# A change to a kernel

A Trainium2 kernel in raw Bass. Each change is traced through the code before it is run; then its result is given, and at the end why.

## The inputs

From the reference program:

~~~python
D_MODEL = 1024
BATCH = 1
SEQ = 256
DEPTH = 1
NSA_HEADS = 8
NSA_KV_GROUPS = 2
NSA_HEAD_DIM = 64
NSA_HEADS_PER_GROUP = NSA_HEADS // NSA_KV_GROUPS
NSA_WIDTH = NSA_HEADS * NSA_HEAD_DIM
NSA_KV_WIDTH = NSA_KV_GROUPS * NSA_HEAD_DIM
CMP_LEN = 32
CMP_STRIDE = 16
SLC_LEN = 64
SLC_TOPN = 16
WINDOW = 512
Q_BLOCK = 128
ROPE_THETA = 500000.0
ROPE_DIM = NSA_HEAD_DIM // 4
HG_HEADS = 4
HG_KEY_DIM = 128
HG_VAL_DIM = 128
HG_WIDTH = HG_HEADS * HG_VAL_DIM
HG_CHUNK = 64
N_GROUPS = 4
EXPERTS_PER_GROUP = 8
N_EXPERTS = N_GROUPS * EXPERTS_PER_GROUP
TOP_K_IN_GROUP = 2
D_FF_EXPERT = 512
RMS_EPS = 1e-6
NEG_INF = -1e30
FORCE_SCORE = 1e4
IN_SPLITS = [NSA_WIDTH, 6 * NSA_KV_WIDTH, 3 * NSA_HEADS,
             HG_HEADS * HG_KEY_DIM, HG_HEADS * HG_KEY_DIM, HG_WIDTH, HG_WIDTH, 2 * D_MODEL]
IN_COLS = sum(IN_SPLITS)
D_MIX = D_MODEL
D_ATTN = D_MIX // 2
D_SSM = D_MIX - D_ATTN
ATTN_HEADS = 4
ATTN_QK_DIM = D_ATTN // (2 * ATTN_HEADS)
ATTN_V_DIM = D_ATTN // ATTN_HEADS
def setup_inputs(seed=0):
    out = dict(first_inputs(seed))
    for name, value in second_inputs(seed + 1).items():
        if name != "x":
            out[name + "_2"] = value
    return out
def setup_inputs(seed=0):
    import zlib
    import numpy as np
    out = dict(_drawn_inputs(seed))
    spreads = {}
    factors = {'attn_norm': 4.212,
     'cmp_pos': 3.187,
     'hg_norm': 3.736,
     'b_grp': 8.0,
     'b_rtr': 7.124,
     'final_norm': 4.387,
     'b_ada_2': 3.291,
     'norm1_g_2': 8.0,
     'lq1_2': 6.937,
     'lk1_2': 5.326,
     'lk2_2': 5.032,
     'subln_g_2': 64.0,
     'ssm_a_re_2': 64.0,
     'ssm_a_im_2': 43.472,
     'ssm_log_dt_2': 47.2,
     'ssm_b_re_2': 58.976,
     'ssm_b_im_2': 64.0,
     'ssm_c_re_2': 54.888,
     'ssm_c_im_2': 53.912,
     'b_glu_2': 177.66,
     'norm2_g_2': 19.895,
     'b_router_2': 49.611,
     'b1_2': 33.774,
     'b2_2': 200.0,
     'final_g_2': 175.103,
     'ffn_norm': 2.928}
    for name, (base, spread) in spreads.items():
        noise = np.random.default_rng([zlib.crc32(name.encode()), seed]).standard_normal(out[name].shape)
        drawn = base * np.exp(spread * noise) if base else spread * noise
        out[name] = jnp.asarray(drawn.astype(out[name].dtype))
    for name, factor in factors.items():
        out[name] = (out[name] * factor).astype(out[name].dtype)
    return out
~~~

## The kernel

This version passes the check below. Parts that the changes do not touch are left out, as marked.

~~~python
import numpy as np
import concourse.bass as bass
from concourse import mybir
from contextlib import ExitStack
F32 = mybir.dt.float32
I32 = mybir.dt.int32
ALU = mybir.AluOpType
ACT = mybir.ActivationFunctionType
AX = mybir.AxisListType
T, D = 256, 1024
NT = T // 128
KC = D // 128
# ... lines 13 to 20 left out
RING = 6
UNIT = 4096
LEVELS = 7
WIDTHS = [("ident", 128), ("ones", 128), ("iota", 64), ("fours", 34), ("before", 128), ("causal", 128),
# ... lines 25 to 27 left out
          ("lvl", LEVELS * 128), ("tie32", 1024)]
CO = {}
NCST = 0
for _n, _w in WIDTHS:
    CO[_n] = (NCST, _w)
    NCST += _w
def constants():
    c = np.zeros((128, NCST), np.float32)
    def put(name, a):
        o, w = CO[name]
# ... lines 38 to 46 left out
    for l in range(LEVELS):
        half, blk = 1 << l, 2 << l
        s_, t_ = p[:, None], p[None, :]
        lv.append((s_ // blk == t_ // blk) & (s_ % blk < half) & (t_ % blk >= half))
    put("lvl", np.stack(lv, 1).reshape(128, -1))
# ... lines 52 to 71 left out
def bass_block_pair(nc, A, out):
    top = ExitStack()
    with top:
# ... lines 75 to 78 left out
        LASTING = {"units_used", "gain_in", "v_chain"} | {f"ring_ready{j}" for j in range(RING)}
# ... lines 80 to 82 left out
            return sems[name]
        def finished():
            return [n for n in sems if n not in LASTING]
        def clear(g, names):
            for n in names:
                g.sem_clear(sems[n])
        def retire(names):
            for n in names:
                cleared.append(sems.pop(n))
        CS = sbuf(top, "CS", [128, CO["lvl"][0]])
        ring = sbuf(top, "ring", [128, RING, UNIT])
        X = sbuf(top, "X", [128, NT, D])
        hn = sbuf(top, "hn", [128, NT, KC, 128])
        hT = sbuf(top, "hT", [128, KC, T])
        grow = sbuf(top, "grow", [128, D])
        st = sbuf(top, "st", [128, 8])
        junk = sbuf(top, "junk", [128, D])
        ps = top.enter_context(nc.psum_tensor("ps", [128, 8, 512], F32))
        def K(name, parts=128):
            o, w = CO[name]
            return CS[0:parts, o:o + w]
        ident = K("ident")
        ring_ready = [S(f"ring_ready{j}") for j in range(RING)]
        units_used = S("units_used")
        units = []
        def cols(w, c0, c1):
            return [(w[0].rearrange("(p t) n -> p t n", t=KC)[:, :, c0:c1], KC, c1 - c0)]
        def rows(w, t0, t1, nt):
            n = w.shape[-1]
# ... lines 112 to 119 stand in the diff
            if w == "Bh0":
                K_BR_HG = len(units)
                units += rows(A["w_br_hg"], 0, 4, 4)
            elif w not in FILL:
                continue
            elif w[0] == "A":
                PLACE[w] = len(units)
                units += cols(A["w_ada_2"], 512 * int(w[1:]), 512 * (int(w[1:]) + 1))
            elif int(w[1:]) % 2 == 0:
# ... lines 129 to 134 stand in the diff
        units += rows(A["w_br_nsa"], 0, 4, 4)
        K_OUT = len(units)
        units += rows(A["w_out"], 0, 4, 8) + rows(A["w_out"], 4, 8, 8)
        K_MOE1 = len(units)
        units += [None] * (3 * NE)
        K_IN2 = len(units)
        units += cols(A["w_in_2"], 1536, 2048) + [None]
        for j in range(3):
            units += cols(A["w_in_2"], 512 * j, 512 * (j + 1))
        K_GLU = len(units)
        units += rows(A["w_glu_2"], 0, 4, 4)
        K_OUT2 = len(units)
        units += rows(A["w_out_2"], 0, 4, 8) + [None] + rows(A["w_out_2"], 4, 8, 8)
        K_SCRATCH = (K_IN2 + 1, K_OUT2 + 1)
        K_MOE2 = len(units)
        units += [None] * (6 * NE)
        def load_unit(sp, k):
            if k >= RING:
                sp.wait_ge(units_used, k - RING + 1)
            if k in K_SCRATCH:
                if k >= RING:
                    sp.wait_ge(ring_ready[k % RING], 16 * (k // RING))
                sp.sem_inc(ring_ready[k % RING], 16)
                return
            if K_MOE1 <= k < K_IN2:
                src, dst = moe1_src(0, k - K_MOE1), moe1_dst(k)
            elif k >= K_MOE2:
                src, dst = moe2_src(0, k - K_MOE2), moe2_dst(k)
            else:
                src, n, w = units[k]
                dst = ring[:, k % RING, 0:n * w].rearrange("p (t n) -> p t n", t=n)
            sp.dma_start(dst, src).then_inc(ring_ready[k % RING], 16)
        def unit_arrived(pe, k):
            pe.wait_ge(ring_ready[k % RING], 16 * (k // RING + 1))
        def unit(k):
            n, w = units[k][1:]
            return ring[:, k % RING, 0:n * w].rearrange("p (t n) -> p t n", t=n)
# ... lines 172 to 175 left out
        def moe1_dst(k):
            return ring[:, k % RING, :].rearrange("p (a c) -> p a c", a=2)
        def moe2_dst(k):
            return ring[:, k % RING, :]
# ... lines 180 to 244 left out
        lvl = sbuf(p1, "lvl", [128, LEVELS * 128])
# ... lines 246 to 287 left out
        s_short, s_lvl = S("short_vectors_in"), S("level_masks_in")
        s_c, s_ca, s_cw = S("cond_in"), S("cond_activated"), S("cond_wide")
        s_cst, s_x, s_grow, s_wc = S("consts_in"), S("x_in"), S("gain_in"), S("cmp_weights_in")
        s_proj, s_pev, s_gate = S("proj_done"), S("proj_kept"), S("gates_ready")
# ... lines 292 to 302 left out
            "hg_out", "hg_squares", "hg_variance", "hg_root", "hg_normed", "hg_gated", "hg_outT", "hg_outT_kept", "hg_bound"))
        b_h, b_hm, b_m, b_mx, b_t, b_tk, b_o, b_x = (S(n) for n in (
            "hg_branch", "hg_branch_gated", "nsa_branch", "mixed", "mixedT", "mixedT_kept", "out_proj", "x1"))
        DEST = [hfT, hqT, (qkv, 0, 512), (qkv, 512, 1024), (qkv, 1024, C_HQ), (hgi, 0, 512), (hgg, 0, 512),
                (mrg, 1024, 1536), (mrg, 1536, 2048), (mrg, 0, 512), (mrg, 512, 1024)]
        STEPS = [(i, ty) for i in range(NT) for ty in range(2)]
        def bc(ap, shape):
            return ap.to_broadcast(shape)
        def follow(steps, order=ORDER):
            for word in order.split():
                name, n = word.rstrip("0123456789"), word.lstrip("ABCDEFGHIJKLMNOPQRSTUVWXYZabcdefghijklmnopqrstuvwxyz")
                if name in steps:
                    steps[name](int(n)) if n else steps[name]()
        def rope(eng, link, t1, t2, cos, sin, shape, tmp):
            n = int(np.prod(shape[1:]))
            names = "abcd"[:len(shape) - 1]
            pat = "p (" + " ".join(names) + ") -> p " + " ".join(names)
            kw = dict(zip(names, shape[1:]))
            b = [tmp[0:shape[0], j * n:(j + 1) * n].rearrange(pat, **kw) for j in range(4)]
            link(eng.tensor_tensor(b[0], t1, cos, ALU.mult))
            link(eng.tensor_tensor(b[1], t2, sin, ALU.mult))
            link(eng.tensor_tensor(b[2], t2, cos, ALU.mult))
            link(eng.tensor_tensor(b[3], t1, sin, ALU.mult))
            link(eng.tensor_tensor(t1, b[0], b[1], ALU.subtract))
            return eng.tensor_tensor(t2, b[2], b[3], ALU.add)
        with nc.Block() as block:
            @block.sync
            def _(sp):
                sp.dma_start(X[:], A["x"][0].rearrange("(i q) d -> q i d", i=NT)).then_inc(s_x, 16)
                sp.dma_start(pos2[:, 0:64], A["cmp_pos"][0]).then_inc(s_short, 16)
# ... lines 333 to 343 stand in the diff
                link = chain(g, "g_chain")
                ng = nc.gpsimd
                g.wait_ge(s_ca, 1)
                ng.tensor_copy(cwide[:], bc(cv[:].rearrange("p (t c) -> p t c", c=1), [128, KC, 32])).then_inc(s_cw, 1)
                g.wait_ge(s_cst, 16)
                g.wait_ge(s_pev, kept("F9"))
                for i in range(NT):
                    cos = K("cos")[:, i * 8:i * 8 + 8].rearrange("p (a c) -> p a c", a=1)
                    sin = K("sin")[:, i * 8:i * 8 + 8].rearrange("p (a c) -> p a c", a=1)
                    q = qkv[:, i, 0:512].rearrange("p (h d) -> p h d", h=8)
                    link(rope(ng, link, q[:, :, 0:8], q[:, :, 8:16], bc(cos, [128, 8, 8]), bc(sin, [128, 8, 8]), [128, 8, 8], rtmp))
                    for c in (768, 1024):
                        k = qkv[:, i, c:c + 128].rearrange("p (h d) -> p h d", h=2)
                        link(rope(ng, link, k[:, :, 0:8], k[:, :, 8:16], bc(cos, [128, 2, 8]), bc(sin, [128, 2, 8]), [128, 2, 8], rtmp))
                for i in range(NT):
                    for ty in range(2):
                        src = qkv[:, i, 768 + 256 * ty:768 + 256 * ty + 128].rearrange("p (g a d) -> p g a d", g=2, a=1)
                        link(ng.tensor_copy(kdup[:, i, 2 * ty:2 * ty + 2], bc(src, [128, 2, 2, 64])))
                    src = qkv[:, i, 512:768].rearrange("p (k g d) -> p g k d", k=2, g=2)
                    link(ng.tensor_copy(kvc[:, i].rearrange("p g (k d) -> p g k d", k=2), src))
                ng.memset(hnf, 0.0).then_inc(s_rope, 1)
            @block.vector
            def _(v):
                link = chain(v, "v_chain")
                nv = nc.vector
                v.wait_ge(s_x, 16)
                v.wait_ge(s_grow, 16)
                n0.dve(v, link)
                def exponents(L):
# ... lines 373 to 378 left out
                def Hpre():
                    v.wait_ge(s_lvl, 16)
# ... lines 381 to 384 left out
                    v.wait_ge(s_pev, kept("F1"))
# ... lines 386 to 394 left out
                def H(n):
                    if n <= LEVELS:
# ... lines 397 to 401 left out
                        v.wait_ge(s_pev, kept("F3"))
# ... lines 403 to 414 left out
                    m = ident if n == 0 else lvl[:, (n - 1) * 128:n * 128]
# ... lines 416 to 427 left out
                def Ho():
# ... lines 429 to 437 left out
                def Hgate():
# ... lines 439 to 441 left out
                def Nkv():
# ... lines 443 to 450 left out
                def Ncmp():
# ... lines 452 to 459 left out
                def Nsc():
# ... lines 461 to 486 left out
                def M(n):
                    i, ty = STEPS[n]
# ... lines 489 to 497 left out
                        ins = nv.tensor_copy(P8[:, :, 0:128], src[:, :, 0:128])
                    link(ins)
                    m8, w8 = wts[:, 32:40], wts[:, 48:56]
                    link(nv.tensor_reduce(m8, P8, AX.X, ALU.max))
                    nv.tensor_scalar(wts[:, 40:48], m8, -0.125, None, ALU.mult).then_inc(s_mx, 1)
                    v.wait_ge(s_exp, n + 1)
                    link(nv.reciprocal(w8, w8))
                    gate = qkv[:, i, C_GATE:C_HQ].rearrange("p (a s b) -> p s a b", s=2, b=3)[:, :, :, 1 + ty]
                    link(nv.tensor_tensor(w8.rearrange("p (s a) -> p s a", s=2), w8.rearrange("p (s a) -> p s a", s=2), gate, ALU.mult))
                    nv.tensor_tensor(P8, P8, bc(w8.rearrange("p (h n) -> p h n", n=1), [128, 8, nk]), ALU.mult).then_inc(s_p, 1)
                def Bh(i):
                    v.wait_ge(b_h, i + 1)
                    v.wait_ge(s_gate, 2)
                    nv.tensor_tensor(mrg[:, i, D:], mrg[:, i, D:], ps[:, 6:8, :].rearrange("p b c -> p (b c)"), ALU.mult).then_inc(b_hm, 1)
                def Bn():
                    v.wait_ge(s_gate, 3)
                    v.wait_ge(b_hm, 2)
                    for i in range(NT):
                        v.wait_ge(b_m, i + 1)
                        link(nv.tensor_tensor(mrg[:, i, 0:D], mrg[:, i, 0:D], ps[:, 4 + 2 * i:6 + 2 * i, :].rearrange("p b c -> p (b c)"), ALU.mult))
                        nv.tensor_tensor(mrg[:, i, 0:D], mrg[:, i, 0:D], mrg[:, i, D:2 * D], ALU.add).then_inc(b_mx, 1)
                    v.wait_ge(s_x, 32)
                    for i in range(NT):
                        v.wait_ge(b_o, i + 1)
                        nv.tensor_tensor(X[:, i, :], X[:, i, :], ps[:, 4 + 2 * i:6 + 2 * i, :].rearrange("p b c -> p (b c)"),
                                         ALU.add).then_inc(b_x, 1)
                follow(dict(Hpre=Hpre, H=H, Ho=Ho, Hgate=Hgate, Nkv=Nkv, Ncmp=Ncmp, Nsc=Nsc, M=M, Bh=Bh, Bn=Bn))
            @block.scalar
            def _(a):
                na = nc.scalar
# ... lines 528 to 534 stand in the diff
                def Ada(j):
# ... lines 536 to 546 stand in the diff
                    src, dst = ps[:, 6 + m % 2, :], DEST[u]
                    if type(dst) is tuple:
                        ins = na.activation(dst[0][:, h, dst[1]:dst[2]], src[:, 0:dst[2] - dst[1]], ACT.Copy)
                    else:
# ... lines 551 to 557 stand in the diff
                    a.wait_ge(h_lb, 1)
                    na.activation(lb, lb, ACT.Sigmoid).then_inc(h_lb, 1)
                    a.wait_ge(h_f, 1)
                    na.activation(hf, hf, ACT.Ln).then_inc(h_ln, 1)
                    a.wait_ge(h_d, 1)
                    na.activation(Dl, Dl, ACT.Exp).then_inc(h_e, 1)
                def H(n):
                    if n < LEVELS:
                        a.wait_ge(h_d, n + 2)
                        na.activation(Dl, Dl, ACT.Exp).then_inc(h_e, 1)
                def Ho():
                    a.wait_ge(h_qk, LEVELS + 1)
                    for i in range(NT):
                        a.wait_ge(h_o, i + 1)
                        na.activation(osq[:, i], ps[:, i, :], ACT.Square).then_inc(h_sq, 1)
                    a.wait_ge(h_v, 1)
                    na.activation(hst[:, 8:16], hst[:, 8:16], ACT.Sqrt).then_inc(h_r, 1)
                def Gate():
                    a.wait_ge(s_pev, kept("F13"))
                    na.activation(qkv[:, :, C_GATE:C_HQ], qkv[:, :, C_GATE:C_HQ], ACT.Sigmoid)
                    na.activation(hgg[:], hgg[:], ACT.Silu).then_inc(s_gate, 1)
                def SigH():
                    a.wait_ge(s_pev, kept("F17"))
                    na.activation(mrg[:, :, D:], mrg[:, :, D:], ACT.Sigmoid).then_inc(s_gate, 1)
                def SigN():
                    a.wait_ge(s_pev, kept("F21"))
                    na.activation(mrg[:, :, 0:D], mrg[:, :, 0:D], ACT.Sigmoid).then_inc(s_gate, 1)
                def Nqk():
                    a.wait_ge(s_tq, 1)
                    for b in range(4):
                        dst = [qT[:, 0:2], qT[:, 2:4], kT[:, 0:2], kT[:, 2:4]][b]
                        na.activation(dst, ps[:, 2 + b, :].rearrange("p (a q) -> p a q", a=2), ACT.Copy).then_inc(s_tqk, 1)
                def Nkv():
                    a.wait_ge(s_tv, 1)
                    na.activation(kvT[:], ps[:, 2, :].rearrange("p (a q) -> p a q", a=2), ACT.Copy).then_inc(s_tvk, 1)
                def Nkc():
                    a.wait_ge(s_kct, 1)
                    na.activation(kcT, ps[:, 3, 0:64], ACT.Copy).then_inc(s_kctk, 1)
                def Nsc():
                    a.wait_ge(s_scs, 1)
                    S16 = Sc[:].rearrange("p i h n -> p (i h) n")[:, :, 0:NCMP]
                    na.activation(S16, S16, ACT.Exp, scale=0.125).then_inc(s_sce, 1)
                def Npc():
                    a.wait_ge(s_pct, 1)
                    for i in range(NT):
                        na.activation(PcT[:, i], ps[0:64, 2 + i, :].rearrange("p (r q) -> p r q", r=4), ACT.Copy).then_inc(s_pctk, 1)
                def Ht():
                    a.wait_ge(h_t, 1)
                    a.wait_ge(s_short, 64)
                    for b in range(2):
                        na.activation(ohT[:, 2 * b:2 * b + 2], ps[:, b, :].rearrange("p (a q) -> p a q", a=2), ACT.Copy,
                                      scale=hgn[:, 0:1]).then_inc(h_tk, 1)
                def M(n):
                    i, ty = STEPS[n]
                    nk = 128 * (i + 1)
                    a.wait_ge(s_mx, n + 1)
                    for h in range(8):
                        row = P[:].rearrange("p s a k -> p (s a) k")[:, h, 0:nk]
# ... lines 616 to 622 stand in the diff
                    if n:
                        a.wait_ge(s_pv, n)
# ... lines 625 to 630 stand in the diff
                    if n == 3:
                        a.dma_start(X[:], A["x"][0].rearrange("(i q) d -> q i d", i=NT)).then_inc(s_x, 16)
                def Nout():
                    a.wait_ge(s_oT, 1)
                    for b in range(2):
                        na.activation(onT[:, 2 * b:2 * b + 2], ps[:, 2 + b, :].rearrange("p (a q) -> p a q", a=2), ACT.Copy).then_inc(s_oTk, 1)
                def Bn():
                    a.wait_ge(b_m, 2)
                    a.dma_start(grow[:], A["ffn_norm"].to_broadcast([128, D])).then_inc(s_grow, 16)
                    for t in range(4):
                        a.wait_ge(b_t, t + 1)
# ... lines 642 to 648 stand in the diff
                def Ada(j):
# ... lines 650 to 657 stand in the diff
                    for t in range(KC):
                        for g in range(4):
                            ins = nt.matmul(ps[32 * g:32 * g + 32, 6 + m % 2, 0:128], cwide[:, t, :], w[:, t, 128 * g:128 * g + 128],
                                            start=t == 0, stop=t == KC - 1, tile_position=(0, 32 * g), skip_group_check=True)
                    ins.then_inc(s_proj, 1)
                def norm():
                    pe.wait_ge(s_cst, 16)
                    n0.pe(pe)
                    pe.wait_ge(s_short, 64)
                    nt.transpose(ps[:, 4, 0:32], pos2, K("ident", 32)[:, 0:32])
                    nt.transpose(ps[:, 4, 32:40], lbn, K("ident", 8)[:, 0:8]).then_inc(s_sh, 1)
                    pe.wait_ge(n0.ev, 4)
                def F(n):
                    if n == 0:
                        norm()
                    u, h = divmod(n, 2)
                    m = kept(f"F{n}")
                    k = PLACE[f"F{n}"]
                    unit_arrived(pe, k)
                    w = unit(k)
                    width = units[k][2]
                    if m > 2:
                        pe.wait_ge(s_pev, m - 2)
                    if type(DEST[u]) is tuple:
                        for t in range(KC):
                            ins = nt.matmul(ps[:, 6 + m % 2, 0:width], hT[:, t, h * 128:h * 128 + 128],
                                            w[:, t, :], start=t == 0, stop=t == KC - 1)
                    else:
                        for cb in range(2):
# ... lines 687 to 691 left out
                def H(n):
                    pe.wait_ge(h_f, 1)
                    pe.wait_ge(s_pev, kept("F3"))
# ... lines 695 to 710 left out
                def Ho():
                    pe.wait_ge(h_am, LEVELS + 2)
                    pe.wait_ge(s_pev, kept("F11"))
# ... lines 714 to 720 left out
                def Ht():
# ... lines 722 to 727 left out
                def Nqk():
# ... lines 729 to 738 left out
                def Nkv():
# ... lines 740 to 744 left out
                def Ncmp():
# ... lines 746 to 754 left out
                def Nkc():
                    pe.wait_ge(s_kcd, 1)
                    nt.transpose(ps[:, 3, 0:64], kcd, K("ident", 64)[:, 0:64]).then_inc(s_kct, 1)
                def Nsc():
                    pe.wait_ge(s_kctk, 1)
                    for i in range(NT):
                        for h in range(8):
                            r = 64 * (h % 2)
                            ins = nt.matmul(ps[:, 4 + h % 2, i * 64 + (h // 2) * 16:i * 64 + (h // 2) * 16 + 16],
                                            qT[r:r + 64, h // 2, i * 128:i * 128 + 128], kcT[r:r + 64, (h // 4) * 32:(h // 4) * 32 + 16],
                                            start=True, stop=True)
                    ins.then_inc(s_sc, 1)
                def Npc():
                    pe.wait_ge(s_pc, 4)
                    for i in range(NT):
                        for r in range(4):
                            ins = nt.transpose(ps[0:64, 2 + i, r * 128:r * 128 + 128], Pc[:, i, r].rearrange("p g n -> p (g n)"), ident)
                    ins.then_inc(s_pct, 1)
                def M(n):
                    i, ty = STEPS[n]
                    pe.wait_ge(s_pctk, 2)
                    if n:
                        pe.wait_ge(s_ptk, [0, 1, 2, 4][n])
                    for h in range(8):
                        par, a4 = h % 2, h // 2
                        r = 64 * par
                        for kb in range(i + 1):
                            c = (a4 % 2) * 256 + kb * 128
                            ins = nt.matmul(ps[:, 2 + 2 * par + a4 // 2, c:c + 128], qT[r:r + 64, a4, i * 128:i * 128 + 128],
                                            kT[r:r + 64, 2 * ty + h // 4, kb * 128:kb * 128 + 128], start=True, stop=True)
                    ins.then_inc(s_s, 1)
                    if ty == 0:
                        pe.wait_ge(h_tk, 2)
                        for r in range(4):
# ... lines 789 to 795 stand in the diff
                        for h in range(8):
# ... lines 797 to 802 stand in the diff
                        for kb in range(i + 1):
                            c = 896 + 256 * ty + (h // 4) * 64
                            ins = nt.matmul(ps[:, i, h * 64:h * 64 + 64], PT[:, kb, s8, :], qkv[:, kb, c:c + 64],
                                            start=False, stop=(ty == 1 and s8 == 7 and kb == i), skip_group_check=True)
# ... lines 807 to 813 stand in the diff
                        for c in range(4):
                            ins = nt.matmul(ps[:, 6 + h, :], ohT[:, c, i * 128:i * 128 + 128], unit(K_BR_HG)[:, c, h * 512:h * 512 + 512],
                                            start=c == 0, stop=c == 3)
                    ins.then_inc(b_h, 1)
# ... lines 818 to 824 stand in the diff
                    for i in range(NT):
                        for c in range(4):
                            ins = nt.transpose(ps[:, 2 + c // 2, (c % 2) * 256 + i * 128:(c % 2) * 256 + i * 128 + 128],
                                               onsa[:, i, c * 128:c * 128 + 128], ident)
                    ins.then_inc(s_oT, 1)
                def Bn():
                    unit_arrived(pe, K_BR_NSA)
                    pe.wait_ge(s_oTk, 2)
                    pe.wait_ge(s_pev, len(FILL))
                    for i in range(NT):
                        if i:
                            pe.wait_ge(b_hm, 2)
                        for h in range(2):
                            for c in range(4):
                                ins = nt.matmul(ps[:, 4 + 2 * i + h, :], onT[:, c, i * 128:i * 128 + 128],
                                                unit(K_BR_NSA)[:, c, h * 512:h * 512 + 512], start=c == 0, stop=c == 3)
                        ins.then_inc(b_m, 1)
                    for t in range(KC):
                        for i in range(NT):
                            pe.wait_ge(b_mx, i + 1)
                            ins = nt.transpose(ps[:, t // 2, (t % 2) * 256 + i * 128:(t % 2) * 256 + i * 128 + 128],
                                               mrg[:, i, t * 128:t * 128 + 128], ident)
                        if t % 2:
                            ins.then_inc(b_t, 1)
                    pe.wait_ge(units_used, K_BR_NSA)
                    pe.sem_inc(units_used, 1)
                    for i in range(NT):
                        for k in range(2):
                            unit_arrived(pe, K_OUT + k)
                            for h in range(2):
                                for c in range(4):
                                    if i == 0 and h == 0:
                                        pe.wait_ge(b_tk, 2 * k + c // 2 + 1)
                                    ins = nt.matmul(ps[:, 4 + 2 * i + h, :], hT[:, 4 * k + c, i * 128:i * 128 + 128],
                                                    unit(K_OUT + k)[:, c, h * 512:h * 512 + 512], start=k == 0 and c == 0,
                                                    stop=k == 1 and c == 3)
# ... lines 861 to 867 stand in the diff
            m = ExitStack()
            nr = 36 if first else 32
            FT = 4 if first else 8
            E = GROUP1 if first else GROUP2
            cap = 128 // E
            n_groups, n_rounds = NE // E, T // cap
            per_group = 12
            UP = 8
            BU = 2 if first else 4
            A0, C0 = 4, 6
            def s(n):
                return S(tag + n)
            wr = sbuf(m, tag + "wr", [128, KC, nr])
            brow = sbuf(m, tag + "brow", [1, nr])
            lgE = sbuf(m, tag + "lgE", [128, NT, 32])
            ex = sbuf(m, tag + "ex", [128, NT, 36])
            rk = sbuf(m, tag + "rk", [128, NT, 36])
            sel = sbuf(m, tag + "sel", [128, NT, 32])
            comb = sbuf(m, tag + "comb", [128, NT, 32])
            posx = sbuf(m, tag + "posx", [128, NT, 32 + E])
            rs = sbuf(m, tag + "rs", [128, 16])
            cnt = sbuf(m, tag + "cnt", [128, 1], I32)
            hTf = hT[:].rearrange("p t q -> p (t q)")
            if not first:
                b1s = sbuf(m, "b1s", [128, 512])
                b2s = wf[0:32, 3072:4096]
                cT = sbuf(m, "cT", [32, T])
                tie32 = wf[:, 4096:5120]
            e3 = ex[:].rearrange("p i n -> p (i n)")
# ... lines 897 to 906 left out
            with nc.Block() as block:
                @block.sync
                def _(sp):
                    also("router_sync", sp)
                    sp.wait_ge(q_in, 64 if first else 128)
                    for k in range(base + (4 if first else 3), base + RING):
# ... lines 913 to 917 left out
                def _(a):
# ... lines 919 to 923 left out
                    if not first:
# ... lines 925 to 927 left out
                        a.dma_start(tie32, A["cst"][:, CO["tie32"][0]:]).then_inc(q_in, 16)
# ... lines 929 to 938 left out
                def _(v):
# ... lines 940 to 961 left out
                    def rank(out, l, g, k):
# ... lines 963 to 966 left out
                        tie = bc((tie32 if k == 32 else K(f"tie{k}")).rearrange("p (g i j) -> p g i j", g=1, i=k), [128, g, k, k])
# ... lines 968 to 1049 left out
            def rounds(pre, used, ready_value, ready, used_base):
# ... lines 1051 to 1063 left out
                def gather(pe):
                    for t in range(KC):
                        for i in range(NT):
                            ins = nc.tensor.matmul(ps[:, A0 + t // 4, (t % 4) * 128:(t % 4) * 128 + 128], hn[:, i, t, :], Pm[:, i, :],
                                                   start=i == 0, stop=i == NT - 1)
                    ins.then_inc(gathered, 1)
                def gather_kept(a):
                    for b in range(2):
                        ins = nc.scalar.activation(xgT[:, 4 * b:4 * b + 4, :].rearrange("p t c -> p (t c)"), ps[:, A0 + b, :], ACT.Copy)
# ... lines 1073 to 1075 left out
                def pe_credit(pe):
                    pe.sem_inc(gatesT, 1)
# ... lines 1078 to 1083 left out
                def pe_pair(pe, it, g):
# ... lines 1085 to 1092 left out
                    def arrived(j):
                        pe.wait_ge(ready[(base + j) % RING], ready_value(it, j))
                    for u in range(UP // 2):
                        arrived(2 * u)
                        arrived(2 * u + 1)
                        for t in range(4 if first else 2):
                            for b in range(1 if first else 4):
                                for e in range(E):
                                    w = ring[:, (base + 2 * u + (e // 2 if first else e)) % RING, :]
# ... lines 1102 to 1115 left out
                    for i in range(NT):
                        ins = nt.transpose(ps[:, A0, i * 128:i * 128 + 128], Pg[:, i, :], ident)
# ... lines 1118 to 1124 left out
                    for u in range((per_group - UP) // 2):
# ... lines 1126 to 1129 left out
                        for t in range(n):
                            for h in range(2):
                                for e in range(E):
                                    w = ring[:, (base + j + (e // 2 if first else e)) % RING, :]
# ... lines 1134 to 1141 left out
                    for i in range(NT):
                        for h in range(2):
                            ins = nt.matmul(ps[:, (A0, C0)[i] + h, :], GT[:, i, :], y[:, 512 * h:512 * h + 512], start=True, stop=True)
# ... lines 1145 to 1164 left out
                def dve_credit(v):
                    v.sem_inc(hid_ready, 1)
                    v.sem_inc(acc_a, 1)
                    v.sem_inc(acc_c, 1)
# ... lines 1169 to 1177 left out
                def dve_pair(v, link, it, g, p):
# ... lines 1179 to 1209 left out
                    nv.tensor_copy(GT[:].rearrange("p i c -> p (i c)"), ps[:, A0, 0:256]).then_inc(gt_kept, 1)
                    v.wait_ge(used, up_used(it, per_group))
                    nv.tensor_copy(y[:, 512:1024], ps[:, C0 + 1, :]).then_inc(y_dve, 1)
                    for i, (b, sm_) in enumerate(((A0, acc_a), (C0, acc_c))):
# ... lines 1214 to 1216 left out
            n6 = per_group // RING
            main = rounds("", units_used, lambda it, j: it * (16 * n6) + 16 * ((base + j) // RING + 1), ring_ready, base)
            o_used = s("more_used")
            o_ready = [s(f"more_ready{j}") for j in range(RING)]
            more = rounds("more_", o_used, lambda it, j: it * (16 * n6) + 16 * (j // RING + 1), o_ready, RING)
# ... lines 1222 to 1234 left out
            with nc.Block() as block:
                @block.sync
                def _(sp):
                    def load(sem_ready, sem_used, k_used, e0, j):
                        e0 = sp.snap(e0)
                        sp.wait_ge(sem_used, k_used)
                        sp.dma_start(w_dst(base + j), w_src(e0, j)).then_inc(sem_ready[(base + j) % RING], 16)
                    with sp.Fori(0, n_groups - 1) as p:
                        for j in range(RING, per_group):
                            load(ring_ready, units_used, sp.snap(p * per_group + (base + j - RING + 1)), E * p, j)
                        for j in range(RING):
                            load(ring_ready, units_used, sp.snap(p * per_group + (base + per_group + j - RING + 1)), E * p + E, j)
                    for j in range(RING, per_group):
                        k = base + (n_groups - 1) * per_group + j
                        sp.wait_ge(units_used, k - RING + 1)
                        sp.dma_start(w_dst(k), w_src(NE - E, j)).then_inc(ring_ready[k % RING], 16)
                    sp.wait_ge(units_used, full_used)
                    most = sp.value_load(cnt[0:1, 0:1], min_val=0, max_val=T)
                    with sp.If(most > cap):
# ... lines 1254 to 1257 left out
                        for j in range(RING):
                            sp.wait_ge(o_used, RING + (n_rounds - 1) * n_groups * per_group)
# ... lines 1260 to 1264 left out
                def _(pe):
# ... lines 1266 to 1270 left out
                    def credit_more():
                        pe.wait_ge(units_used, full_used)
                        credit_(pe)
                        pe.sem_inc(o_used, RING)
# ... lines 1275 to 1311 left out
        Bn = sbuf(s5t, "Bn", [128, 2, 16, 16])
# ... lines 1313 to 1319 left out
        def z_loads(sp):
# ... lines 1321 to 1328 left out
            for i, n in enumerate(("ssm_b_re_2", "ssm_b_im_2")):
                sp.dma_start(Bn[:, i], A[n][0].rearrange("(j g) p c -> (g p) j c", j=16)).then_inc(f_sv, 16)
# ... lines 1331 to 1373 left out
        def z_tables(g):
# ... lines 1375 to 1392 left out
            for k, (x, y_, op) in enumerate(((0, 1, ALU.subtract), (1, 0, ALU.add))):
                ng.tensor_tensor(tmp[:, 0], Bn[:, x], zrb, ALU.mult)
                link(ng.tensor_tensor(tmp[:, 1], Bn[:, y_], zib, ALU.mult))
# ... lines 1396 to 1434 left out
        m, _ = mixture("m1_", K_MOE1, moe1_src, moe1_dst, "w_rtr", "b_rtr", 2, True, n1, after1, True,
                       dict(router_sync=z_loads, router_pe=z_pe, router_act=z_act, router_act_end=z_act_end, router_gpsimd=z_gpsimd,
# ... lines 1437 to 1465 left out
        with nc.Block() as block:
            @block.sync
            def _(sp):
                sp.wait_ge(s_grow, 64)
                for k in range(K_IN2 + 3, K_IN2 + RING):
# ... lines 1471 to 1518 left out
        slot = K_SCRATCH[0] % RING
# ... lines 1520 to 1537 left out
        ORDER2 = "P0 I0 R0 P1 I1 P2 C0 R1 P3 I2 G0 J0 P4 C1 R2 G1 H0 P5 S0 P6 C2 S1 I3 X0 X1 G2 E0 P7 T0 O0 E1 T1 O1 J1 J2 " \
                 "U3 H1 H2 N K L0 V3 C3 D G3 J3 H3 L1 Glu Out"
# ... lines 1540 to 1542 left out
        with nc.Block() as block:
            @block.sync
            def _(sp):
                for k in range(K_IN2 + RING, K_MOE2 + 3):
                    load_unit(sp, k)
            @block.tensor
            def _(pe):
# ... lines 1550 to 1552 left out
                def P(n):
# ... lines 1554 to 1568 left out
                    if h:
                        pe.wait_ge(s2_proj, n + 1)
                        pe.sem_inc(units_used, 2 if u == 0 else 1)
# ... lines 1572 to 1646 left out
                def Glu():
# ... lines 1648 to 1659 left out
                    pe.sem_inc(units_used, 1)
                def Out():
# ... lines 1662 to 1671 left out
                    pe.sem_inc(units_used, 3)
                follow(dict(P=P, I=I, C=C, S=Sc, T=Tr, O=O, K=Attn, L=MixA, Glu=Glu, Out=Out), ORDER2)
            @block.scalar
            def _(a):
# ... lines 1676 to 1731 left out
                follow(dict(P=P, J=J, S=Sc, X=X_, T=Tr, N=N, K=Attn, D=Rows, Glu=Glu), ORDER2)
# ... lines 1733 to 1736 left out
            def _(v):
# ... lines 1738 to 1758 left out
                def H(q):
# ... lines 1760 to 1830 left out
                follow(dict(G=G, H=H, R=R, U=rotate, V=scan, S=Sc, E=E, N=N, Out=Out), ORDER2)
# ... lines 1832 to 1864 left out
def kernel(**inputs):
# ... lines 1866 to 1871 left out
    for name, a in list(inputs.items()) + [("cst", constants())]:
# ... lines 1873 to 1879 left out
~~~

## The check

Each version is built for the chip and then run in the instruction-level simulator with its race detector on. The run must end, and the outputs must be finite and agree with the reference within bounds. A version can fail by a data race, a semaphore race, a deadlock, NaN or inf, wrong values, a read of memory that it has not written, or a refusal by the build. The simulator fills memory that was never written with NaN and refuses most reads of bytes that still belong to an earlier tile.

## Change 1, to the kernel above

~~~diff
--- before.py
+++ after.py
@@ -112,8 +112,9 @@
             return [(w[0].rearrange("(t p) n -> p t n", t=nt)[:, t0:t1, :], t1 - t0, n)]
         SECT = [(C_HF, C_HI), (C_HQ, C_HF), (0, 512), (512, 1024), (1024, C_HQ), (C_HI, C_HG), (C_HG, C_MRG)] + \
                [(C_MRG + 512 * j, C_MRG + 512 * (j + 1)) for j in (2, 3, 0, 1)]
-        ORDER = "A0 A1 F0 F1 Hpre F2 F3 H0 F4 H1 F5 H2 F6 H3 F7 H4 F8 H5 F9 H6 Nrope F10 H7 F11 H8 Nqk F12 Ho Nkv F13 A2 Gate Hgate " \
-                "Ncmp Ht F14 Nkc F15 Nsc A3 F16 Npc M0 F17 SigH Q0 A4 M1 F18 Q1 M2 F19 A5 Q2 A6 M3 F20 F21 Bh0 SigN Q3 Bh1 A7 Nout A8 A9 A10 A11 Bn"
+        ORDER = "A0 F0 F1 Hpre F2 F3 H0 F4 H1 F5 H2 F6 H3 F7 H4 F8 H5 F9 H6 Nrope F10 H7 F11 H8 A1 Nqk F12 Ho Nkv F13 Gate Hgate " \
+                "Ncmp A2 Ht F14 Nkc F15 Nsc A3 F16 Npc A4 M0 F17 Qt0 A5 Qv0 SigH M1 F18 Qt1 A6 Qv1 M2 F19 A7 A8 Qt2 A9 Qv2 M3 F20 F21 " \
+                "Bh0 Qt3 A10 SigN Qv3 Bh1 A11 Nout Bn"
         FILL = [w for w in ORDER.split() if w[0] in "FA" and w[1].isdigit()]
         PLACE = {}
         for w in ORDER.split():
@@ -129,6 +130,22 @@
                 PLACE[w] = PLACE[f"F{int(w[1:]) + 1}"] = len(units)
                 c0, c1 = SECT[int(w[1:]) // 2]
                 units += cols(A["w_in"], c0, c1)
+        FREES, held = {}, []
+        for w in ORDER.split():
+            if w not in FILL + ["Bh0", "Bh1"]:
+                continue
+            if w == "Bh0" or w[0] == "F" and int(w[1:]) % 2 == 0:
+                held = [w]
+            elif w[0] == "A" and held:
+                held.append(w)
+            else:
+                FREES[w] = max(len(held), 1)
+                held = []
+        WORDS = ORDER.split()
+        def branches_until(w):
+            return sum(b in WORDS[:WORDS.index(w)] for b in ("Bh0", "Bh1"))
+        def fills_until(w):
+            return sum(f in FILL for f in WORDS[:WORDS.index(w)])
         def kept(w):
             return FILL.index(w) + 1
         K_BR_NSA = len(units)
@@ -333,11 +350,11 @@
                 sp.dma_start(pos2[:, 64:128], A["cmp_pos"][0]).then_inc(s_short, 16)
                 sp.dma_start(lbn, A["hg_lb_logits"].rearrange("r (h k) -> (r h) k", h=4)).then_inc(s_short, 16)
                 sp.dma_start(hgn[:], A["hg_norm"].rearrange("a v -> v a")).then_inc(s_short, 16)
-                for k in range(5):
+                for k in range(RING):
                     load_unit(sp, k)
                 sp.dma_start(Wc[0:64], A["w_cmp_k"][0].rearrange("(l d) e -> d l e", l=32)).then_inc(s_wc, 16)
                 sp.dma_start(Wc[64:128], A["w_cmp_v"][0].rearrange("(l d) e -> d l e", l=32)).then_inc(s_wc, 16)
-                for k in range(5, K_MOE1 + 4):
+                for k in range(RING, K_MOE1 + 4):
                     load_unit(sp, k)
             @block.gpsimd
             def _(g):
@@ -528,7 +545,6 @@
                 a.dma_start(grow[:], A["attn_norm"].to_broadcast([128, D])).then_inc(s_grow, 16)
                 a.dma_start(cv[:], A["c_2"][0].rearrange("(p t) -> p t", t=KC)).then_inc(s_c, 16)
                 a.dma_start(CS[:], A["cst"][:, 0:CO["lvl"][0]]).then_inc(s_cst, 16)
-                a.dma_start(lvl[:], A["cst"][:, CO["lvl"][0]:CO["tie32"][0]]).then_inc(s_lvl, 16)
                 a.wait_ge(s_c, 16)
                 na.activation(cv[:], cv[:], ACT.Silu).then_inc(s_ca, 1)
                 n0.act(a)
@@ -536,11 +552,14 @@
                     m = kept(f"A{j}")
                     a.wait_ge(s_proj, m)
                     na.activation(modrow[:, j, :], ps[:, 6 + m % 2, 0:128], ACT.Copy).then_inc(s_pev, 1)
-                    a.sem_inc(units_used, 1)
+                    if f"A{j}" in FREES:
+                        a.sem_inc(units_used, FREES[f"A{j}"])
                 def F(n):
                     u, h = divmod(n, 2)
                     m = kept(f"F{n}")
                     a.wait_ge(s_proj, m)
+                    if n == 0:
+                        a.dma_start(lvl[:], A["cst"][:, CO["lvl"][0]:CO["tie32"][0]]).then_inc(s_lvl, 16)
                     if n == 14:
                         a.wait_ge(h_a, LEVELS + 2)
                         a.wait_ge(s_cmp, 1)
@@ -551,7 +570,7 @@
                         ins = na.activation(dst[:, 2 * h:2 * h + 2, :].rearrange("p a b -> p (a b)"), src, ACT.Sigmoid if u == 0 else ACT.Copy)
                     ins.then_inc(s_pev, 1)
                     if h:
-                        a.sem_inc(units_used, 1)
+                        a.sem_inc(units_used, FREES[f"F{n}"])
                 def Hpre():
                     a.wait_ge(s_sh, 1)
                     na.activation(sm[:, 384:424], ps[:, 4, 0:40], ACT.Copy).then_inc(s_shk, 1)
@@ -616,7 +635,7 @@
                         ins = na.activation(row, row, ACT.Exp, bias=wts[:, 40 + h:41 + h], scale=0.125,
                                             accum_out=wts[:, 48 + h:49 + h])
                     ins.then_inc(s_exp, 1)
-                def Q(n):
+                def Qt(n):
                     i, ty = STEPS[n]
                     a.wait_ge(s_pt, n + 1)
                     a.wait_ge(h_t, 1)
@@ -625,6 +644,8 @@
                     for kb in range(i + 1):
                         na.activation(PT[:, kb], ps[:, 2 + 2 * kb:4 + 2 * kb, :].rearrange("p b (c q) -> p (b c) q", c=4),
                                       ACT.Copy).then_inc(s_ptk, 1)
+                def Qv(n):
+                    i, ty = STEPS[n]
                     if ty:
                         a.wait_ge(s_pv, n + 1)
                         na.activation(onsa[:, i], ps[:, i, :], ACT.Copy).then_inc(s_o, 1)
@@ -642,7 +663,7 @@
                         na.activation(hT[:, 2 * t:2 * t + 2, :].rearrange("p t q -> p (t q)"), ps[:, t, :],
                                       ACT.Copy).then_inc(b_tk, 1)
                 follow(dict(F=F, A=Ada, Hpre=Hpre, H=H, Ho=Ho, Gate=Gate, SigH=SigH, SigN=SigN, Nqk=Nqk, Nkv=Nkv, Nkc=Nkc, Nsc=Nsc,
-                            Npc=Npc, Ht=Ht, M=M, Q=Q, Nout=Nout, Bn=Bn))
+                            Npc=Npc, Ht=Ht, M=M, Qt=Qt, Qv=Qv, Nout=Nout, Bn=Bn))
             @block.tensor
             def _(pe):
                 nt = nc.tensor
@@ -650,8 +671,8 @@
                     m = kept(f"A{j}")
                     unit_arrived(pe, PLACE[f"A{j}"])
                     pe.wait_ge(s_cw, 1)
-                    if m > kept("F21"):
-                        pe.wait_ge(b_hm, 2)
+                    if branches_until(f"A{j}"):
+                        pe.wait_ge(b_hm, branches_until(f"A{j}"))
                     if m > 2:
                         pe.wait_ge(s_pev, m - 2)
                     w = unit(PLACE[f"A{j}"])
@@ -789,7 +810,7 @@
                             o = ps[:, i, :].rearrange("p (g r d) -> p g r d", g=2, r=4)[:, :, r, :]
                             nt.matmul(o, PcT[:, i, r, :], vcb.rearrange("p (g d) -> p g d", g=2), start=r == 0, stop=False,
                                       skip_group_check=True)
-                def Q(n):
+                def Qt(n):
                     i, ty = STEPS[n]
                     pe.wait_ge(s_p, n + 1)
                     for kb in range(i + 1):
@@ -797,6 +818,8 @@
                             ins = nt.transpose(ps[:, 2 + 2 * kb + h // 4, (h % 4) * 128:(h % 4) * 128 + 128],
                                                P[:, h // 4, h % 4, kb * 128:kb * 128 + 128], ident)
                     ins.then_inc(s_pt, 1)
+                def Qv(n):
+                    i, ty = STEPS[n]
                     pe.wait_ge(s_ptk, [1, 2, 4, 6][n])
                     for s8 in range(8):
                         h = 2 * (s8 % 4) + s8 // 4
@@ -807,7 +830,7 @@
                     ins.then_inc(s_pv, 1)
                 def Bh(i):
                     unit_arrived(pe, K_BR_HG)
-                    pe.wait_ge(s_pev, kept("F21"))
+                    pe.wait_ge(s_pev, fills_until(f"Bh{i}"))
                     if i:
                         pe.wait_ge(b_hm, 1)
                     for h in range(2):
@@ -818,7 +841,7 @@
                     if i:
                         pe.wait_ge(b_h, 2)
                         pe.wait_ge(units_used, K_BR_HG)
-                        pe.sem_inc(units_used, 1)
+                        pe.sem_inc(units_used, FREES["Bh1"])
                 def Nout():
                     pe.wait_ge(s_o, 2)
                     pe.wait_ge(s_ptk, 6)
@@ -861,7 +884,7 @@
                         ins.then_inc(b_o, 1)
                     pe.wait_ge(b_o, 2)
                     pe.sem_inc(units_used, 2)
-                follow(dict(F=F, A=Ada, H=H, Ho=Ho, Ht=Ht, Nqk=Nqk, Nkv=Nkv, Ncmp=Ncmp, Nkc=Nkc, Nsc=Nsc, Npc=Npc, M=M, Q=Q,
+                follow(dict(F=F, A=Ada, H=H, Ho=Ho, Ht=Ht, Nqk=Nqk, Nkv=Nkv, Ncmp=Ncmp, Nkc=Nkc, Nsc=Nsc, Npc=Npc, M=M, Qt=Qt, Qv=Qv,
                             Bh=Bh, Nout=Nout, Bn=Bn))
         p1.close()
         def mixture(tag, base, w_src, w_dst, router, bias, topk, first, norm, after, acc_in_x, beside={}):
~~~

### Trace

1. Hunks in order.
- ORDER: only A0 leads, A1 to A11 move, Q splits into Qt and Qv. This sets FILL, PLACE, kept() and banks `6 + m % 2`.
- New tables: FREES, branches_until, fills_until.
- Sync: six units load before Wc instead of five.
- Scalar: the lvl DMA moves into F(0). Ada and F credit `units_used` by FREES.
- Scalar and tensor: Q becomes Qt and Qv.
- Tensor Ada: waits `b_hm` by branches_until.
- Bh: waits `s_pev` by fills_until, and Bh1 credits FREES["Bh1"].

2. Numbering of fills (kept): A0=1, F0=2, F1=3, F2 to F11=4 to 13, A1=14, F12=15, F13=16, A2=17, F14=18, F15=19, A3=20, F16=21, A4=22, F17=23, A5=24, F18=25, A6=26, F19=27, A7=28, A8=29, A9=30, F20=31, F21=32, A10=33, A11=34. All 34 appear once.
Units: A0 is 0, F0/F1 is 1, F10/F11 is 6, A1 is 7, F12/F13 is 8, A2 is 9, F14/F15 is 10, A3 is 11, F16/F17 is 12, A4 is 13, A5 is 14, F18/F19 is 15, A6 is 16, A7 to A9 are 17 to 19, F20/F21 is 20, Bh is 21, A10 is 22, A11 is 23. K_BR_NSA is 24, the same as 12+11+1 before, so K_MOE1 stays 27 and later slots keep their alignment.

3. Do the credits free a slot too early? FREES by hand:
- A0 finds held empty: 1.
- F0 sets held, and F1 closes it with 1.
- A1, A2 and A3 fall between closed pairs: 1 each.
- F16 holds, A4 is appended and gets no entry, F17 gives 2.
- A5 gives 1.
- F18 holds, A6 is appended, F19 gives 2.
- A7, A8 and A9 give 1 each; F21 gives 1.
- Bh0 holds, A10 is appended, Bh1 gives 2. A11 gives 1.

The total is 24. At F17 the count goes from 12 to 14, after `a.wait_ge(s_proj, m)` with m=23. The Trainium skill's TensorE page says MATMULs complete in program order, so A4's reads of unit 13 are also over. Unit 18 needs `units_used` 13 and is freed correctly. A4 without an entry is skipped by `if f"A{j}" in FREES`, so no KeyError arises. Every odd F has an entry.

4. The two-engine credit at Bh1: `pe.wait_ge(units_used, K_BR_HG)` waits 21, the sum through F21 (units 0 to 20). ACT gives nothing for A10, so no ACT increment can mix with PE's `sem_inc(units_used, 2)`. Before it `pe.wait_ge(b_h, 2)` covers the reads of Bh1, and A10's matmul is earlier on the same queue. A11's ACT credit follows `s_proj` 34, whose matmul is issued after PE's increment. Bn then waits 24 = 21+2+1. No ambiguous increment remains.

5. Can the ring starve? Load k waits `units_used >= k-5`. A4 (unit 13) needs 8; F19/F18's unit 15 needs 10; A6 (16) needs 11; A10 (22) needs 17, and 21 exist by then; A11 (23) needs 18. BR_NSA (24) needs 19. The pending double credits never sit below a value that a unit read inside their pairs requires: unit 13 needs 8 with 12 there, unit 16 needs 11 with 15 there, unit 22 needs 17 with 21 there. The sixth initial load, k=5, meets no wait because `k >= RING` is false, and its slot is unused.

6. PSUM around Bh. Do Bh0's banks 6 and 7 collide with fills? Bh0 waits `s_pev` fills_until = 32, so F20 (bank 7) and F21 (bank 6) are evacuated. A10 is m=33, bank 7. branches_until("A10") is 1, so it waits `b_hm` 1, attached to the DVE multiply that read `ps[:, 6:8, :]`. Bh1 waits `s_pev` 33, so ACT has read A10's bank, and `b_hm` 1. A11 is m=34, bank 6, behind `b_hm` 2. F fills carry no branch wait, and none follows Bh0. The bank × quadrant exclusion that the Trainium skill's PSUM page asks for holds.

7. Start: F0 is now m=2 with no `s_pev` wait. Bank 6 has no earlier printed fill, since A0 took bank 7. F1 (m=3, bank 7) waits `s_pev` 1, A0's copy. norm writes bank 4 and waits `n0.ev` 4. The banks of n0.pe are left out; but its evacuation wait stands before F0.

8. Does moving lvl leave a read before its write? DVE Hpre begins with `v.wait_ge(s_lvl, 16)`, and the level masks read later on DVE follow it. The DMA is issued once in F(0) after `s_proj` 2. F0 on PE depends on A0, norm and n0.dve, which precedes Hpre on DVE. No cycle, and 16 is reached once.

9. The Q split. `follow` parses "Qt0" as name "Qt" and n "0"; DVE has neither name. PE Qt writes banks 2 to 5 and posts `s_pt`; ACT Qt copies to PT and posts `s_ptk`; PE Qv waits `[1, 2, 4, 6][n]`. Both halves define i and ty, and Qv's ACT part keeps n for `if n == 3`. The PT overwrite guard `a.wait_ge(s_pv, n)` stays in Qt, met by Qv(n-1), which precedes Qt(n) on PE.

10. Cycles between PE and ACT, by hand.
- n=0: PE M0, F17 (needs `s_pev` 21), Qt0, A5 (needs 22, A4, ahead of M0 on ACT), Qv0 (needs `s_ptk` 1, from ACT Qt0, ahead of A5 on ACT).
- n=2: F19 needs 25, A7 26, A8 27 (F19 on ACT, after ACT M2, whose `s_mx` 3 comes from PE M2 already issued). Qt2 needs `s_p` 3, A9 needs 28, Qv2 needs `s_ptk` 4 from ACT Qt2 ahead of A9.
- Last: F20 needs 29, F21 needs 30, Bh0 needs 32. ACT reaches F21 after M3, which needs PE M3 and DVE M3, both earlier. DVE then runs Bh0 with `s_gate` 2, given by SigH before M1. Qt3, A10, Qv3 (`s_ptk` 6), Bh1 (`s_pev` 33; ACT A10 stands before SigN). DVE Bh1, then A11; ACT gets there after Qv3's `s_pv` 4.

Every wait points backwards in some queue.

11. Middle: A2 now follows Ncmp on PE and Gate on ACT. PE A2 needs `s_pev` 15 (F12). ACT A2 waits on PE Ncmp, whose body is left out; its printed ACT partner Nkv and the Gate for DVE Hgate both stand before A2 on ACT. A1 sits between H8 and Nqk and needs `s_pev` 12. F14's guards `h_a` and `s_cmp` are unmoved.

12. SigH needs kept("F17")=23 and comes after F17; SigN needs 32 and comes after F21. gpsimd waits kept("F9")=11, computed. Bn waits `len(FILL)` = 34. Where modrow lies is left out; A8 to A10 write their rows earlier than before, and a shared buffer there cannot be judged.

13. Weighing: no printed line gives a fault. The riskiest new access is A10's matmul into bank 7 between the two Bh products; it is closed by `pe.wait_ge(b_hm, branches_until(f"A{j}"))` on one side and `fills_until("Bh1")` = 33 on the other. What remains is an alias of modrow or hidden banks in Ncmp and H. A pass is the forecast.

Verdict before the run: it passes the check (chance of passing: 88 in 100).

### Result

The version passed the check. It also gave the right result on a Trainium2 chip.

## Why change 1 passed

A near version failed with a data race:

~~~text
RaceCondition: Single-core race (core 0)
READ(ring) without proper synchronization with prior op WRITE(ring) that updates ring_ready0 to 64, but this READ only waited on ring_ready0 >= 48. The prior op is SDMA packets on HWDGE queue of SP (qSPDynamicHW) engines 0,1,2,3,4,5,6,7,8,9,10,11,12,13,14,15 (#25 on engine 0).
Prior Instruction I-90 :  SP DMACopy wait:S[units_used]>=13 out=[dt.float32@ring_set:[[24576, 128], [512, 8], [1, 512]]] in=[dt.float32@in_w_ada_2_dram_set+4096:[[6144, 1024], [1, 1], [1, 512]]] queue=qSPDynamicHW mode=Copy oob_is_err=True cce_op=AluOpType.bypass single_packet=False ant_dge_precooked=False  update:S[ring_ready0]+=16
[cut]
~~~

From that version to this one (the hunks that bear on the fault; 3 others are left out):

~~~diff
--- before.py
+++ after.py
@@ -131,4 +131,20 @@
                 c0, c1 = SECT[int(w[1:]) // 2]
                 units += cols(A["w_in"], c0, c1)
+        FREES, held = {}, []
+        for w in ORDER.split():
+            if w not in FILL + ["Bh0", "Bh1"]:
+                continue
+            if w == "Bh0" or w[0] == "F" and int(w[1:]) % 2 == 0:
+                held = [w]
+            elif w[0] == "A" and held:
+                held.append(w)
+            else:
+                FREES[w] = max(len(held), 1)
+                held = []
+        WORDS = ORDER.split()
+        def branches_until(w):
+            return sum(b in WORDS[:WORDS.index(w)] for b in ("Bh0", "Bh1"))
+        def fills_until(w):
+            return sum(f in FILL for f in WORDS[:WORDS.index(w)])
         def kept(w):
             return FILL.index(w) + 1
@@ -537,5 +553,6 @@
                     a.wait_ge(s_proj, m)
                     na.activation(modrow[:, j, :], ps[:, 6 + m % 2, 0:128], ACT.Copy).then_inc(s_pev, 1)
-                    a.sem_inc(units_used, 1)
+                    if f"A{j}" in FREES:
+                        a.sem_inc(units_used, FREES[f"A{j}"])
                 def F(n):
                     u, h = divmod(n, 2)
@@ -554,5 +571,5 @@
                     ins.then_inc(s_pev, 1)
                     if h:
-                        a.sem_inc(units_used, 1)
+                        a.sem_inc(units_used, FREES[f"F{n}"])
                 def Hpre():
                     a.wait_ge(s_sh, 1)
~~~

The easiest place to break is a fill standing between the two halves of an F pair: `F16 Npc A4 M0 F17`. Both halves read unit 12 (slot 0); A4 is unit 13. `load_unit` lets unit 18 overwrite slot 0 once `units_used` reaches 13, and that count must mean "units 0 to 12 are all finished". Through A3 it is 12.

In the near version `Ada` credited 1 each time, so A4 alone made it 13 while F17 still had unit 12 to read. The message fits: I-90 waits `units_used` >= 13, loads `w_ada_2` from column 4096 = 512 × 8 (A8, unit 18) and raises `ring_ready0` to 64. The READ waited only for 48 = 16 × (12 // 6 + 1), the arrival of unit 12. The reading instruction is cut; likely it is an F17 matmul.

Here A4 is appended to `held` and gets no FREES entry, so `if f"A{j}" in FREES` skips its credit. F17 pays `FREES[f"F{n}"]` = 2, after `s_proj` 23, taking 12 to 14. The rule comes from the code: a counting credit frees units in load order, so a unit may be credited only when every earlier unit is done. In the old ORDER no A stood inside a pair, which made one credit each safe.

The trace in hindsight. The forecast was right. Step 3 decided it: A4 has no entry, F17 gives 2, the count jumps from 12 to 14, and unit 18 needs 13. That is the exact slot of the near version's race. No step that carries the verdict is false, but step 1 is wrong that A1 to A11 all move: A3 stays between Nsc and F16, still fill 20 and unit 11. Step 10 also leaves out that `s_mx` is posted by DVE's M (`.then_inc(s_mx, 1)`), not by PE. The numbering 1 to 34, the units 0 to 23 and the credit total of 24 all recount. Step 13 ranked A10's use of bank 7 as riskier than the ring credit; it closed that access correctly too. Step 7 (banks of `n0.pe`), step 11 (body of Ncmp) and step 12 (place of modrow) rested on left-out lines; the pass settles those doubts for the simulator, and the separate chip run gave the right result.

To carry over. When fills are reordered in a ring whose loads wait on a single counting semaphore, recount for every load that the awaited value implies the slot's previous unit is finished, especially where a unit's uses are split around another unit.
